# A change to a kernel

A Trainium2 kernel in raw Bass. Each change is traced through the code before it is run; then its result is given, and at the end why.

## The inputs

From the reference program:

~~~python
D_MODEL = 1024
BATCH = 1
SEQ = 512
DEPTH = 2
GRID_W = 64
CTX_LEN = 256
EPS = 1e-6
ROPE_BASE = 10000.0
NEG_INF = -1e30
D_MIX = D_MODEL
GROUP_W = D_MIX // 4
MLA_HEADS = 4
MLA_NOPE = 64
MLA_ROPE = 32
MLA_V = GROUP_W // MLA_HEADS
MLA_Q_RANK = D_MODEL // 4
MLA_KV_RANK = D_MODEL // 8
Q_BLOCK = 128
FN_W = GROUP_W
FN_GROUPS = 4
NA_HEADS = 4
NA_HD = GROUP_W // NA_HEADS
NA_WIN_H = 8
NA_WIN_W = 16
NA_QCOL = 16
NA_KCOL = NA_QCOL + NA_WIN_W
CV_W = GROUP_W
CV_K = 31
D_FF = 4 * D_MODEL
IN_WIDTHS = (MLA_Q_RANK, MLA_KV_RANK, MLA_ROPE, GROUP_W, GROUP_W, GROUP_W, FN_W, 2 * CV_W)
D_IN = MLA_Q_RANK + MLA_KV_RANK + MLA_ROPE + 3 * GROUP_W + FN_W + 2 * CV_W
kernel_name = "hybrid_mla_fnet_natten_conformer_dit"
_drawn_inputs = setup_inputs
def setup_inputs(seed: int = 0) -> dict:
    key = jax.random.key(seed)
    ks = iter(jax.random.split(key, 32))
    def nrm(shape, scale):
        return jax.random.normal(next(ks), shape, jnp.float32) * scale
    def gain(shape):
        return 1.0 + nrm(shape, 0.05)
    L = DEPTH
    return {
        "x": nrm((BATCH, SEQ, D_MODEL), 1.0),
        "c": nrm((BATCH, D_MODEL), 1.0),
        "ctx": nrm((BATCH, CTX_LEN, D_MODEL), 1.0),
        "c_ctx": nrm((D_MODEL,), 1.0),
        "w_mod": nrm((L, D_MODEL, 6 * D_MODEL), 0.5 * D_MODEL ** -0.5),
        "b_mod": nrm((L, 6 * D_MODEL), 0.01),
        "norm1_g": gain((L, D_MODEL)),
        "norm2_g": gain((L, D_MODEL)),
        "w_in": nrm((L, D_MODEL, D_IN), D_MODEL ** -0.5),
        "mla_q_norm": gain((L, MLA_Q_RANK)),
        "mla_w_uq": nrm((L, MLA_Q_RANK, MLA_HEADS * (MLA_NOPE + MLA_ROPE)), MLA_Q_RANK ** -0.5),
        "mla_kv_norm": gain((L, MLA_KV_RANK)),
        "mla_w_ukv": nrm((L, MLA_KV_RANK, MLA_HEADS * (MLA_NOPE + MLA_V)), MLA_KV_RANK ** -0.5),
        "na_rpb": nrm((L, NA_HEADS, 2 * NA_WIN_H - 1, 2 * NA_WIN_W - 1), 0.5),
        "cv_w_dw": nrm((L, CV_K, CV_W), CV_K ** -0.5),
        "cv_b_dw": nrm((L, CV_W), 0.01),
        "cv_ln_g": gain((L, CV_W)),
        "cv_ln_b": nrm((L, CV_W), 0.01),
        "w_out": nrm((L, D_MIX, D_MODEL), D_MIX ** -0.5),
        "w_ff1": nrm((L, D_MODEL, D_FF), D_MODEL ** -0.5),
        "w_ff2": nrm((L, D_FF, D_MODEL), D_FF ** -0.5),
        "final_g": gain((D_MODEL,)),
    }
def setup_inputs(seed=0):
    import zlib
    import numpy as np
    out = dict(_drawn_inputs(seed))
    spreads = {}
    factors = {'ctx': 3.145,
     'b_mod': 2.688,
     'norm1_g': 5.208,
     'mla_q_norm': 8.0,
     'mla_w_uq': 2.798,
     'mla_kv_norm': 8.0,
     'na_rpb': 7.895,
     'cv_b_dw': 8.0,
     'cv_ln_g': 7.353,
     'cv_ln_b': 8.0}
    for name, (base, spread) in spreads.items():
        noise = np.random.default_rng([zlib.crc32(name.encode()), seed]).standard_normal(out[name].shape)
        drawn = base * np.exp(spread * noise) if base else spread * noise
        out[name] = __import__('jax').numpy.asarray(drawn.astype(out[name].dtype))
    for name, factor in factors.items():
        out[name] = (out[name] * factor).astype(out[name].dtype)
    return out
~~~

## The kernel

This version passes the check below. Parts that the changes do not touch are left out, as marked.

~~~python
from contextlib import ExitStack
import concourse.bass as bass
from concourse import mybir
F32 = mybir.dt.float32
F32R = mybir.dt.float32r
ACT = mybir.ActivationFunctionType
ALU = mybir.AluOpType
AX_X = mybir.AxisListType.X
P = 128
D = 1024
KT = D // P
LAT, CTX = 512, 256
T = LAT + CTX
LAYERS = 2
ROWS, COLS = 8, 64
HEADS = 4
HD = 64
FFC = 4
TAPS, HALO = 31, 15
CTX0 = HALO + LAT + HALO
PADW = CTX0 + CTX + 2 * HALO
CONVW = PADW - 2 * HALO
EPS = 1e-6
MLA_SCALE = 96 ** -0.5
# ... lines 25 to 31 left out
PE_ = PF + KT
NPAR = PE_ + 1
SH1, SC1, GT1, SH2, SC2, GT2 = (KT * i for i in range(6))
TILES = ["a0", "g0", "a1", "g1", "kv", "kr", "q0", "q1", "f0", "f1", "nq0", "nq1", "nk0", "nk1", "nv0", "nv1"]
# ... lines 36 to 74 left out
RAWS = 4
# ... lines 76 to 80 left out
NORMS = 2 * LAYERS + 1
BOTH = KT // 2
TAIL = KT + BOTH
def sweeps(k):
    return SWEEPS[0 if k <= 2 else 1]
# ... lines 86 to 91 left out
def trunk(nc, x, panels, mods, par, w_uq, w_ukv, bias, rope, dft, dft_ch, out):
    ctx = ExitStack()
    with ctx:
# ... lines 95 to 107 left out
        ROW = T * 4
        X = new("X", [P, KT, T])
# ... lines 110 to 113 left out
        RAW = new("RAW", [P, RAWS, 1024])
        WLO = at("WLO", [P, RAWS, 1024], F32R, places["RAW"])
        WHI = new("WHI", [P, RAWS, 1024], F32R)
        YPAD = new("YPAD", [P, 2, PADW])
        NAQ = new("NAQ", [P, 2, T])
        NAK = new("NAK", [P, 2, T])
        CACC = new("CACC", [P, 2, CONVW])
# ... lines 121 to 125 left out
        PAR = new("PAR", [P, NPAR])
        MODT = new("MODT", [P, LAYERS, 48, 2])
        AC = new("AC", [P, LAYERS, 2, KT, 2])
        CSILU = new("CSILU", [P, KT, 2])
        MODROW = new("MODROW", [P, 512])
        ACC = new("ACC", [P, 2, 512])
        MT = new("MT", [P, 2, 4])
        NMX = new("NMX", [P, 2, 24])
        SUM = new("SUM", [P, 2, 24])
        RIN = new("RIN", [P, 2, 24])
        assert base + top[0] <= nc.sbuf_usable_end, (base + top[0], nc.sbuf_usable_end)
        MPRO = [at(f"MPRO{c}", [P, MPARTS, 1024], F32, o) for c, o in enumerate(
            [places["CHI"], places["CHI"] + 16384, places["CHI"] + 32768, places["HHI"]])]
        ACCP = at("ACCP", [P, MOD0, 3, 512], F32, places["HLO"])
        h0 = places["HHI"]
        QT = at("QT", [P, HEADS, T], F32, h0)
        KTT = at("KTT", [P, HEADS, T], F32, h0 + 4 * ROW)
# ... lines 143 to 152 left out
        PTN = at("PTN", [P, 3, 4, P], F32, places["YPAD"])
        RSTDC = at("RSTDC", [P, T], F32, l0 + 6 * ROW)
        KVA = at("KVA", [P, T], F32, c0)
        RKV = at("RKV", [P, T], F32, c0 + ROW)
        SQQ = at("SQQ", [P, 2, T], F32, c0 + 2 * ROW)
        AB = [at("AB0", [P, 6, 256], F32, c0 + 2 * ROW), at("AB1", [P, 6, 256], F32, l0 + 2 * ROW)]
        FU = at("FU", [P, 2, T], F32, c0 + 4 * ROW)
        KRT = at("KRT", [P, T], F32, c0 + 6 * ROW)
        ROT = at("ROT", [P, T], F32, c0 + 7 * ROW)
        SQC = at("SQC", [P, 2, T], F32, l0 + 6 * ROW)
        RSTD = at("RSTD", [P, T], F32, places["YPAD"])
        SQA = at("SQA", [P, T], F32, places["YPAD"] + ROW)
        PTC = at("PTC", [P, 2, 2, CTX], F32, places["YPAD"])
        XN = at("XN", [P, 2, T], F32, places["NAQ"])
        HT = at("HT", [P, 2, T], F32, places["NAK"])
        SQ = at("SQ", [P, 2, T], F32, places["CACC"])
# ... lines 169 to 173 left out
        PS = ctx.enter_context(nc.psum_tensor("PS", [P, 8 * 512], F32))
        G = [PS[:, 0:1024], PS[:, 1024:2048]]
        bank = [PS[:, 512 * b:512 * (b + 1)] for b in range(8)]
        STAT = PS[:, 2048:2048 + T]
# ... lines 178 to 180 left out
        def sem(name):
            return ctx.enter_context(nc.semaphore(name))
        raw_in = [sem(f"raw_in{i}") for i in range(RAWS)]
        hi_done, lo_done, w_used = sem("hi_done"), sem("lo_done"), sem("w_used")
        held_done = sem("held_done")
        job_done, pads_ready = sem("job_done"), sem("pads_ready")
        g_free = [sem("g_free0"), sem("g_free1")]
        par_in, x_in, const_in, c_ready, row_zero, ones_set, consts = (
            sem(n) for n in ("par_in", "x_in", "const_in", "c_ready", "row_zero", "ones_set", "consts"))
        mpro_in = [sem(f"mpro_in{c}") for c in range(MOD0)]
        mpro_dve, mpro_pool, mod_step, mod_row, mod_col, mod_diag, mod_part, mod_done = (
# ... lines 192 to 199 stand in the diff
            return ([sem(f"{n}_l{k}") for k in L2] for n in names)
        (bias_in, rope_in, wu_in, in_evac, glu_done, conv_step, kv_stat, kv_ln, kv_rstd, q_stat, q_ln,
         q_rstd, kvn_ready, qn_ready, kr_part, kr_ready, q_nope, q_part, kt_ready,
         dft_used, cat_hi, cat_lo) = per_layer(
            "bias_in", "rope_in", "wu_in", "in_evac", "glu_done", "conv_step", "kv_stat", "kv_ln",
            "kv_rstd", "q_stat", "q_ln", "q_rstd", "kvn_ready", "qn_ready", "kr_part", "kr_ready", "q_nope",
            "q_part", "kt_ready", "dft_used", "cat_hi", "cat_lo")
        dft_in = [[sem(f"dft_in{s}_l{k}") for s in range(2)] for k in L2]
        (mean_done, cen_done, csq_done, var_done, cln_done, crstd_done, cn_done) = per_layer(
            "mean_done", "cen_done", "csq_done", "var_done", "cln_done", "crstd_done", "cn_done")
        def per_att(n):
            return [[sem(f"{n}_{a}_l{k}") for a in ("na", "mla")] for k in L2]
        (s_ready, s_bias, nm_ready, exp_done, ri_ready, pn_ready, t_ready, pt_ready, pt_used) = (
            per_att(n) for n in ("s_ready", "s_bias", "nm_ready", "exp_done", "ri_ready", "pn_ready", "t_ready",
                                 "pt_ready", "pt_used"))
        hid_hi, hid_lo = per_layer("hid_hi", "hid_lo")
        out_ready, out_sent = sem("out_ready"), [sem("out_sent0"), sem("out_sent1")]
        def pcol(l, c, n=1):
            return PAR[:, l * PL + c:l * PL + c + n]
        EPSC = PAR[:, PE_:PE_ + 1]
        def nth(k, g):
            return 2 * (k - 1) + g
# ... lines 222 to 226 left out
        JOBS = [["kn0", "kn1", "kn2", "kn3", "vm0", "vm1", "q0", "q1", "q2", "q3", "vn0", "vn1", "vn2"]
# ... lines 228 to 232 left out
        G_IN.append(G_FF[0] + 64 + BOTH)
# ... lines 234 to 247 left out
        S_RING, T_RING, P_RING = [3, 2], [2, 1], 3
# ... lines 249 to 254 left out
        CAT_ORDER = [6, 7, 4, 5, 2, 3, 0, 1]
# ... lines 256 to 268 left out
        def _(sp):
# ... lines 270 to 292 left out
            for l in L2:
                sp.wait_ge(w_used, ON_PE[P_IN[l]] + 1)
                sp.dma_start(WUQ[:], w_uq[l]).then_inc(wu_in[l], 16)
                sp.dma_start(WUKV[:], w_ukv[l]).then_inc(wu_in[l], 16)
                if l == 0:
# ... lines 298 to 301 left out
                    sp.dma_start(BM[:], bias[1]).then_inc(bias_in[1], 16)
                    sp.dma_start(CS[64:P, :], rope).then_inc(rope_in[1], 16)
# ... lines 304 to 310 left out
            for g, (a, b) in enumerate(sweeps(NORMS - 1)):
# ... lines 312 to 317 left out
        def _(act):
# ... lines 319 to 328 left out
            def square(k, t, n0):
                kt, over = tail_step(k, t)
                a, b = whole(over)
                n = n0 + t
                act.wait_ge(g_free[n % 2], n // 2 + 1)
# ... lines 334 to 347 stand in the diff
                if k:
# ... lines 349 to 361 stand in the diff
                for t in range(TAIL):
                    q = ahead_in_tail(p0, t)
                    if t <= BOTH:
                        split_hi(q % RAWS, q)
                    if t == KT + 1:
                        rstd_sweep(k, 0)
                    if t:
                        square(k, t - 1, n0)
                    if t > KT + 1 and k < NORMS - 1:
                        for kt in range(2):
                            modulate(k, 0, 2 * (t - KT - 2) + kt)
                    if t > KT and q:
                        split_hi(q % RAWS, q)
                square(k, TAIL - 1, n0)
                if k < NORMS - 1:
                    modulate(k, 0, BOTH)
# ... lines 378 to 385 stand in the diff
                if f:
                    act.wait_ge(cat_lo[l], f)
                c = CAT_ORDER[f]
                for a, b, src, func, kw, perm in pieces:
                    for dst in (CTMP[:, a:b], CHI[:, c, a:b]):
                        if perm:
                            dst = dst.rearrange("p (c r) -> p c r", r=ROWS)
                        last = act.activation(dst, src, func, **kw)
                last.then_inc(cat_hi[l], 1)
            def attention(l, a):
                us = units(l, a)
                f = (4, 6)[a]
                def probs(u):
# ... lines 399 to 403 left out
                    act.activation(PEXP[:, u % P_RING, 0:n], s_at(a, u, n), ACT.Exp, bias=NMX[:, a, u:u + 1],
                                   scale=(1.0, MLA_SCALE)[a], accum_out=SUM[:, a, u:u + 1]).then_inc(
                        exp_done[l][a], 1)
                def turned(u):
                    h, q, c = us[u]
                    act.wait_ge(t_ready[l][a], u + 1)
                    if a == 0:
# ... lines 411 to 413 left out
                        dst = PTN[:, u % P_RING, 0:n // P, :]
                        src = t_at(a, u, n).rearrange("p (t q) -> p t q", q=P)
                    else:
# ... lines 417 to 420 left out
                        dst = big[:, :, q * P:(q + 1) * P]
                        src = t_at(a, u, n).rearrange("p (t q) -> p t q", q=P)
                    act.activation(dst, src, ACT.Copy).then_inc(pt_ready[l][a], 1)
# ... lines 424 to 431 left out
                if a == 0:
                    act.wait_ge(conv_step[l], 2 * TAPS)
# ... lines 434 to 440 left out
                    if l == 0 and a == 0 and s % 6 == 4 and s < 24:
                        mod_copy(8 + s // 6)
            def conv_squares(l):
                w = T if l == 0 else LAT
                for ct in range(2):
# ... lines 446 to 459 stand in the diff
                    if l == 0 and ct:
                        mod_copy(6)
                    act.wait_ge(cn_done[l], 2)
                    kw = dict(bias=pcol(l, PLB + ct), scale=pcol(l, PLG + ct))
                    pieces = [(0, LAT, CACC[:, ct, 0:LAT].rearrange("p (r c) -> p c r", r=ROWS), ACT.Silu, kw, True)]
                    if l == 0:
                        pieces.append((LAT, T, CACC[:, ct, CTX0:CTX0 + CTX], ACT.Silu, kw, False))
                    cat_tile(l, ct, pieces)
            act.wait_ge(par_in, 16)
            act.activation(CSILU[:].rearrange("p a b -> p (a b)"), PAR[:, PC:PC + 2 * KT], ACT.Silu).then_inc(c_ready, 1)
            act.wait_ge(x_in, 16)
# ... lines 471 to 482 stand in the diff
                        for kt in range(KT):
                            modulate(0, g, kt)
                for i in range(16):
                    p = P_IN[l] + i
# ... lines 487 to 489 left out
                    wt = width(l, tile)
                    src = G[n % 2][:, 0:wt]
# ... lines 492 to 494 left out
                    free = g_free[n % 2]
                    ct = int(tile[-1]) if tile[-1].isdigit() else 0
                    if tile[0] == "a":
                        act.activation(CACC[:, ct, 0:wt], src, ACT.Copy).then_inc(free, 1)
                    elif tile[0] == "g":
                        if ct:
                            act.wait_ge(glu_done[l], 1)
# ... lines 502 to 525 stand in the diff
                for h in range(HEADS):
                    last = act.activation(KTT[64:96, h, :], KRT[64:96, :], ACT.Copy)
                last.then_inc(kt_ready[l], 1)
                for i, job in enumerate(JOBS[l]):
                    n = G_JOB[l] + i
                    if job[:2] == "ab":
                        continue
                    act.wait_ge(job_done, JD[l] + i + 1)
                    j = int(job[-1])
                    free = g_free[n % 2]
                    if job[:2] == "kn":
                        act.activation(KTT[0:64, j, :], G[n % 2][0:64, 0:T], ACT.Copy).then_inc(free, 1)
                    elif job[0] == "q":
                        act.activation(QT[0:64, j, 0:w], G[n % 2][0:64, 0:w], ACT.Copy).then_inc(q_nope[l], 1)
                    else:
                        V = VM if job[:2] == "vm" else VN
                        act.activation(V[:, 3 * j:3 * j + 3, :].rearrange("p t d -> p (t d)"), G[n % 2][:, 0:T],
                                       ACT.Copy).then_inc(free, 1)
                    if job == "kn3":
                        conv_squares(l)
                    if job == "q0":
                        conv_rstd(l)
                    if l == 0 and i % 6 == 3:
                        mod_copy(MOD0 + i // 6)
                conv_tiles(l)
                slices = 5 if l == 0 else 4
                for s in range(2, slices):
                    act.wait_ge(dft_used[l], s - 1)
                    act.dma_start(DFT[:, s % 2, :], dft[s]).then_inc(dft_in[l][s % 2], 16)
                if l == 0:
                    mod_copy(7)
                for ct in range(2):
                    n = G_DFT[l] + ct
                    act.wait_ge(job_done, JD[l] + len(JOBS[l]) + ct + 1)
                    pieces = [(0, LAT, G[n % 2][:, 0:LAT], ACT.Copy, dict(scale=(LAT * HD) ** -0.5), False)]
                    if l == 0:
                        pieces.append((LAT, T, G[n % 2][:, LAT:T], ACT.Copy, dict(scale=(CTX * HD) ** -0.5), False))
# ... lines 563 to 568 left out
                def chunk(l, j, last_chunk):
                    w = T if l == 0 else LAT
                    for idx, (kind, i) in enumerate(steps_of(l, last_chunk)):
# ... lines 572 to 581 left out
                        if i < KT:
                            act.wait_ge(w_used, j * (2 * KT) + (ON_PE[P_FF[l]] + i + 1))
                            if i >= 2:
                                act.wait_ge(hid_lo[l], j * KT + (i - 1))
# ... lines 586 to 595 left out
        def _(pe):
# ... lines 597 to 634 left out
            def total(k, g):
                a, b = sweeps(k)[g]
                pe.wait_ge(sq_added, (TAIL - 1) * k - (BOTH if g == 0 else 0))
                pe.matmul(STAT[:, a:b], ONES[:], SQA[:, a:b], start=True, stop=True).then_inc(total_done, 1)
            def tail(k, p0, n0):
                for t in range(TAIL):
                    m, over = tail_step(k, t)
# ... lines 642 to 653 stand in the diff
                        total(k, 0)
            def first_two(k, panels_at, n, lo_count, j):
                for g in range(2):
                    for i in range(2):
                        if g == 0:
# ... lines 659 to 662 left out
                        for kt in range(KT):
                            if i == 0:
                                pe.wait_ge(hlo_ready, KT * (2 * k + g) + kt + 1)
                            if k and g == 0 and i == 0 and kt == KT // 2:
                                total(k, 1)
                            mm = three(G[(n + i) % 2], kt, panels_at[i] % RAWS, HHI, HLO, kt, [sweeps(k)[g]],
# ... lines 669 to 671 left out
            def stat(kt):
                pe.wait_ge(sq_ready, kt + 1)
                for a, b in spans(T):
                    mm = pe.matmul(STAT[:, a:b], ONES[:], SQ[:, kt % 2, a:b], start=(kt == 0), stop=(kt == KT - 1))
                mm.then_inc(sq_used, 1)
            def attention(l, a):
                us = units(l, a)
                per, ph = len(us) // 2, len(us) // HEADS
                def scores(u):
# ... lines 681 to 683 left out
                    q0 = (LAT if c else 0) + q * P
                    if a == 0:
# ... lines 686 to 688 left out
                        src = [(o, NAK[hp, h // 2, x0:x1]) for o, x0, x1 in keys]
                    else:
                        lhs = QT[0:96, h, q0:q0 + P]
                        keys = [(0, LAT, T)] if c else [(0, 0, LAT), (LAT, LAT, T)]
                        src = [(o, KTT[0:96, h, x0:x1]) for o, x0, x1 in keys]
# ... lines 694 to 707 left out
                def values(u):
# ... lines 709 to 716 left out
                    dst = av_at(0, int(c))[HD * (h % 2):HD * (h % 2) + HD, q * P:(q + 1) * P]
# ... lines 718 to 767 left out
            def conv_variance(l):
                w = T if l == 0 else LAT
                pe.wait_ge(cen_done[l], 2)
                for ct in range(2):
                    pe.wait_ge(csq_done[l], ct + 1)
                    for a, b in spans(w):
                        mm = pe.matmul(STAT[:, a:b], ONES[:], SQC[:, ct, a:b], start=(ct == 0), stop=(ct == 1))
                mm.then_inc(var_done[l], 1)
# ... lines 776 to 781 left out
            for l in L2:
                w = T if l == 0 else LAT
                k = 2 * l
                for i in range(16):
# ... lines 786 to 794 left out
                    wt = width(l, TILES[i])
                    for kt in range(KT):
                        if l == 1 and i == 0:
                            pe.wait_ge(hlo_ready, KT * 2 * k + kt + 1)
                            if kt == KT // 2:
                                total(2, 1)
                        if l == 1 and wt == T:
                            pe.wait_ge(hlo_ready, KT * (2 * k + 1) + kt + 1)
                        mm = three(G[n % 2], kt, p % RAWS, HHI, HLO, kt, spans(wt), kt == 0, kt == KT - 1)
                    mm.then_inc(w_used, 1)
                    if TILES[i] == "q1":
                        pe.wait_ge(*in_sq(l, "kv"))
                        for a, b in spans(T):
                            mm = pe.matmul(STAT[:, a:b], ONES[:], RKV[:, a:b], start=True, stop=True)
# ... lines 809 to 815 stand in the diff
                        mm.then_inc(q_stat[l], 1)
                conv_mean(l)
                pe.wait_ge(wu_in[l], 32)
                pe.wait_ge(kvn_ready[l], 1)
                for i, job in enumerate(JOBS[l]):
                    n = G_JOB[l] + i
                    j = int(job[-1])
                    pe.wait_ge(g_free[n % 2], n // 2)
                    dst = G[n % 2]
                    if job[:2] == "kn":
                        for a, b in spans(T):
                            mm = pe.matmul(dst[0:64, a:b], WUKV[:, 64 * j:64 * j + 64], KVA[:, a:b], start=True, stop=True)
                    elif job[:2] == "vm":
                        for t in range(3):
                            mm = pe.matmul(dst[:, 256 * t:256 * t + 256], KVA[:, (3 * j + t) * P:(3 * j + t + 1) * P],
                                           WUKV[:, 256:512], start=True, stop=True)
                    elif job[0] == "q":
                        if j == 0:
                            pe.wait_ge(qn_ready[l], 1)
                        for ct in range(2):
                            for a, b in spans(w):
                                mm = pe.matmul(dst[:, a:b], WUQ[:, ct, P * j:P * j + P], QA[:, ct, a:b], start=(ct == 0),
                                               stop=(ct == 1))
                    elif job[:2] == "vn":
# ... lines 840 to 922 left out
        def _(dve):
# ... lines 924 to 927 left out
            def mod_turned(c, src):
                dve.wait_ge(mod_col, c + 1)
                for v in range(2):
                    last = dve.tensor_tensor(MODT[:, 0, 4 * c:4 * c + 4, v], src[:, :, v],
                                             pcol(0, PB + 4 * c, 4), ALU.add)
                last.then_inc(mod_done, 1)
            def mod_finish(l, c, cc):
                dve.wait_ge(mod_col, c + 1)
                for v in range(2):
                    last = dve.tensor_tensor(ACC[:, v, :].rearrange("p (i r) -> p i r", r=P),
                                             MODSUM[v].rearrange("p (i r) -> p i r", r=P),
                                             IDENT[:].unsqueeze(1).broadcast_to([P, 4, P]), ALU.mult)
                last.then_inc(mod_diag, 1)
                dve.wait_ge(mod_diag, cc + 1)
                for v in range(2):
                    last = dve.tensor_reduce(MT[:, v, :], ACC[:, v, :].rearrange("p (i r) -> p i r", r=P), AX_X, ALU.add)
                last.then_inc(mod_part, 1)
                dve.wait_ge(mod_part, cc + 1)
                for v in range(2):
                    last = dve.tensor_tensor(MODT[:, l, bass.ds(4 * cc, 4), v], MT[:, v, :],
                                             PAR[:, bass.ds(l * PL + PB + 4 * cc, 4)], ALU.add)
                last.then_inc(mod_done, 1)
            def mod_partial(p, s, m, j):
# ... lines 951 to 954 left out
                for kk in range(2):
                    for v in range(2):
                        n = 2 * kk + v
                        src = RAW[:, p % RAWS, 512 * kk:512 * (kk + 1)]
                        cs = CSILU[:, 2 * s + kk, v:v + 1]
                        if s == 0 and kk == 0:
                            if v == 0:
                                dve.wait_ge(mod_done, j * 4 + (12 + c))
                            dve.tensor_scalar(ACC[:, v, :], src, cs, None, ALU.mult).then_inc(mod_step, 1)
                        else:
                            dve.wait_ge(mod_step, j * 64 + (4 * m + n - 1))
                            dve.scalar_tensor_tensor(ACC[:, v, :], src, cs, ACC[:, v, :], ALU.mult,
                                                     ALU.add).then_inc(mod_step, 1)
            def coef(l, n):
                for v in range(2):
# ... lines 970 to 977 stand in the diff
            def finished(g, kt):
                a, b = sweeps(NORMS - 1)[g]
                i = KT * g + kt
                if kt == 0:
                    dve.wait_ge(rstd_ready, nth(NORMS - 1, g) + 2)
                if i >= 2:
                    dve.wait_ge(out_sent[kt % 2], 16 * (i // 2))
                dve.scalar_tensor_tensor(OUTT[:, kt % 2, 0:b - a], X[:, kt, a:b], PAR[:, PF + kt:PF + kt + 1],
# ... lines 986 to 992 stand in the diff
                        split_lo(q % RAWS, WEIGHTS[q])
                    m, over = tail_step(k, t)
                    if BOTH <= t < KT:
                        dve.wait_ge(held_done, BOTH * (k - 1) + t - BOTH + 1)
                    else:
                        dve.wait_ge(w_used, ON_PE[p0 + m] + 1)
                    residual(l, m, n0 + t, gate, over)
                    if t > KT + 1:
                        for kt in range(2):
# ... lines 1002 to 1009 stand in the diff
                dve.wait_ge(cat_hi[l], f + 1)
                dve.tensor_tensor(CLO[:, c, 0:w], CTMP[:, 0:w], CHI[:, c, 0:w].bitcast(F32), ALU.subtract).then_inc(
                    cat_lo[l], 1)
            def residual(l, m, n, gate, over):
                for a, b in over:
                    v = int(a == LAT)
                    last = dve.scalar_tensor_tensor(X[:, m, a:b], G[n % 2][:, a:b], MODT[:, l, gate + m, v:v + 1],
                                                    X[:, m, a:b], ALU.mult, ALU.add)
                last.then_inc(g_free[n % 2], 1)
            def attention(l, a):
                us = units(l, a)
                per = len(us) // 2
                def maxima(u):
# ... lines 1023 to 1026 left out
                    if a == 0 and not c:
                        dve.tensor_tensor(S[:, 0:256], S[:, 0:256], BM[:, VARIANT[q], h, :], ALU.add).then_inc(
# ... lines 1029 to 1032 left out
                    else:
                        dve.tensor_reduce(RIN[:, a, u:u + 1], S, AX_X, ALU.max, negate=True).then_inc(s_bias[l][1], 1)
                        dve.wait_ge(s_bias[l][1], u + 1)
                        dve.tensor_scalar(NMX[:, a, u:u + 1], RIN[:, a, u:u + 1], MLA_SCALE, None, ALU.mult).then_inc(
                            nm_ready[l][a], 1)
                def norm(u):
# ... lines 1039 to 1044 left out
                    dve.tensor_scalar(pr, pr, RIN[:, a, u:u + 1], None, ALU.mult).then_inc(pn_ready[l][a], 1)
                if a == 0:
                    dve.wait_ge(bias_in[l], 16)
# ... lines 1048 to 1056 left out
            def glu(l, ct):
# ... lines 1058 to 1062 left out
                last = dve.tensor_tensor(y, CACC[:, ct, 0:LAT].rearrange("p (c r) -> p c r", r=ROWS),
                                         SIG[:, 0:LAT].rearrange("p (c r) -> p c r", r=ROWS), ALU.mult)
                if l == 0:
                    last = dve.tensor_tensor(YPAD[:, ct, CTX0 + HALO:CTX0 + HALO + CTX], CACC[:, ct, LAT:T],
                                             SIG[:, LAT:T], ALU.mult)
                last.then_inc(glu_done[l], 1)
            def conv_tap(l, at):
                ct, tap = CONV_ORDER[at]
                wide = CONVW if l == 0 else LAT
                acc, y = CACC[:, ct, 0:wide], YPAD[:, ct, tap:tap + wide]
                if tap == 0:
                    dve.wait_ge(glu_done[l], ct + 1)
                    dve.tensor_scalar(acc, y, pcol(l, PCW + ct), pcol(l, PCB + ct), ALU.mult, ALU.add).then_inc(
                        conv_step[l], 1)
                else:
                    dve.wait_ge(conv_step[l], CONV_ORDER.index((ct, tap - 1)) + 1)
                    dve.scalar_tensor_tensor(acc, y, pcol(l, PCW + 2 * tap + ct), acc, ALU.mult, ALU.add).then_inc(
                        conv_step[l], 1)
            def conv_center(l):
                w = T if l == 0 else LAT
                dve.wait_ge(mean_done[l], 1)
                for ct in range(2):
                    for a, b in spans(w):
                        s = 0 if a == 0 else CTX0 - LAT
                        y = CACC[:, ct, a + s:b + s]
                        last = dve.scalar_tensor_tensor(y, STAT[:, a:b], -1.0 / 256, y, ALU.mult, ALU.add)
                    last.then_inc(cen_done[l], 1)
            def conv_low(l):
                w = T if l == 0 else LAT
                dve.wait_ge(crstd_done[l], 1)
                for ct in range(2):
                    for a, b in spans(w):
                        s = 0 if a == 0 else CTX0 - LAT
                        y = CACC[:, ct, a + s:b + s]
                        last = dve.tensor_tensor(y, y, RSTDC[:, a:b], ALU.mult)
                    last.then_inc(cn_done[l], 1)
            dve.memset(ONES[:], 1.0).then_inc(ones_set, 1)
# ... lines 1100 to 1106 left out
            for c in range(MOD0):
                dve.wait_ge(mpro_in[c], 16)
                for n, (v, kt) in enumerate(turns):
                    src = MPRO[c][:, kt // 2, 512 * (kt % 2):512 * (kt % 2 + 1)]
                    before = [i for i in range(n) if turns[i][0] == v]
                    if before:
                        dve.wait_ge(mpro_dve, c * len(turns) + before[-1] + 1)
                        dve.scalar_tensor_tensor(ACCP[:, c, v, :], src, CSILU[:, kt, v:v + 1], ACCP[:, c, v, :],
                                                 ALU.mult, ALU.add).then_inc(mpro_dve, 1)
                    else:
                        dve.tensor_scalar(ACCP[:, c, v, :], src, CSILU[:, kt, v:v + 1], None, ALU.mult).then_inc(
                            mpro_dve, 1)
                if c:
                    mod_turned(c - 1, MODCOL)
            for p in range(AHEAD):
                split_lo(p, p)
            mod_turned(MOD0 - 1, MODCOL)
            dve.wait_ge(mod_done, 4)
            coef(0, 0)
            for l in L2:
                w = T if l == 0 else LAT
                k = 2 * l
                if l == 0:
                    dve.wait_ge(rstd_ready, 1)
                    for i in range(2 * KT + 1):
                        if i < 2 * KT:
                            a, b = SWEEPS[0][i // KT]
                            if i >= 2:
                                dve.wait_ge(hhi_ready, i - 1)
# ... lines 1136 to 1141 stand in the diff
                    if i + AHEAD < 16:
                        split_lo((p + AHEAD) % RAWS, WEIGHTS[p + AHEAD])
                    tile, n = TILES[i], G_IN[l] + i
                    if tile in ("a1", "kv"):
                        glu(l, 0 if tile == "a1" else 1)
# ... lines 1147 to 1149 left out
                    if tile == "kr":
                        dve.wait_ge(rope_in[l], 16)
                        dve.wait_ge(w_used, ON_PE[p] + 1)
                        dve.tensor_tensor(KRT[64:96, :], G[n % 2][64:96, 0:T], CS[64:96, :], ALU.mult)
                        dve.tensor_tensor(ROT[64:96, :], G[n % 2][96:128, 0:T], CS[96:128, :], ALU.mult).then_inc(
                            g_free[n % 2], 1)
                        dve.wait_ge(g_free[n % 2], n // 2 + 1)
                        dve.tensor_tensor(KRT[64:96, :], KRT[64:96, :], ROT[64:96, :], ALU.add).then_inc(kr_ready[l], 1)
                    if tile == "f0":
                        dve.wait_ge(kv_rstd[l], 1)
                        dve.scalar_tensor_tensor(KVA[:], KVA[:], pcol(l, PKVN), RKV[:], ALU.mult, ALU.mult).then_inc(
                            kvn_ready[l], 1)
                    if tile == "nq0":
                        dve.wait_ge(q_rstd[l], 1)
                        for ct in range(2):
                            last = dve.scalar_tensor_tensor(QA[:, ct, 0:w], QA[:, ct, 0:w], pcol(l, PQN + ct),
                                                            SQQ[:, 0, 0:w], ALU.mult, ALU.mult)
                        last.then_inc(qn_ready[l], 1)
                conv_center(l)
                for i, job in enumerate(JOBS[l]):
                    n = G_JOB[l] + i
                    j = int(job[-1])
                    if job[0] == "q":
                        dve.wait_ge(q_nope[l], j + 1)
                        if j:
                            dve.wait_ge(q_part[l], 2 * j)
                        dve.tensor_tensor(QT[64:96, j, 0:w], G[n % 2][64:96, 0:w], CS[64:96, 0:w], ALU.mult)
                        dve.tensor_tensor(ROT[64:96, 0:w], G[n % 2][96:128, 0:w], CS[96:128, 0:w], ALU.mult).then_inc(
                            g_free[n % 2], 1)
                        dve.wait_ge(g_free[n % 2], n // 2 + 1)
                        dve.tensor_tensor(QT[64:96, j, 0:w], QT[64:96, j, 0:w], ROT[64:96, 0:w], ALU.add).then_inc(
# ... lines 1181 to 1183 left out
                    elif job[:2] == "ab":
# ... lines 1185 to 1201 left out
                def chunk(l, j, last_chunk):
                    w = T if l == 0 else LAT
                    for idx, (kind, i) in enumerate(steps_of(l, last_chunk)):
# ... lines 1205 to 1215 left out
                        if i < KT:
                            dve.wait_ge(hid_hi[l], j * KT + (i + 1))
                            dve.tensor_tensor(CLO[:, i, 0:w], SQF[:, i % 2, 0:w], CHI[:, i, 0:w].bitcast(F32),
                                              ALU.subtract).then_inc(hid_lo[l], 1)
# ... lines 1220 to 1231 left out
                tail(2 * l + 2, P_LAST[l] + KT, G_FF[l] + 16 * FFC - KT, GT2)
        @block.gpsimd
        def _(pool):
# ... lines 1235 to 1239 left out
            step = 0
            for c in range(MOD0):
                pool.wait_ge(mpro_in[c], 16)
                for n, kt in enumerate(V1_POOL):
                    src = MPRO[c][:, kt // 2, 512 * (kt % 2):512 * (kt % 2 + 1)]
                    dst = ACC[:, 0, :] if n else ACCP[:, c, 2, :]
                    if n:
                        pool.wait_ge(mpro_pool, step)
                    pool.tensor_scalar(dst, src, CSILU[:, kt, 1:2], None, ALU.mult).then_inc(mpro_pool, 1)
                    step += 1
                    if n:
                        pool.wait_ge(mpro_pool, step)
                        pool.tensor_tensor(ACCP[:, c, 2, :], ACCP[:, c, 2, :], dst, ALU.add).then_inc(mpro_pool, 1)
                        step += 1
            def xnorm(k, g, kt):
                a, b = sweeps(k)[g]
                if kt == 0:
# ... lines 1257 to 1262 stand in the diff
                pool.wait_ge(sq_ready, KT + TAIL * (k - 1) + t + 1)
                if t >= 2:
                    pool.wait_ge(sq_added, (TAIL - 1) * (k - 1) + t - 1)
                pool.tensor_tensor(SQA[:, a:b], SQA[:, a:b], SQ[:, t % 2, a:b], ALU.add).then_inc(sq_added, 1)
            def halos(l):
                pool.wait_ge(hlo_ready, 2 * KT * (2 * l + 1))
                pool.memset(YPAD[:], 0.0).then_inc(pads_ready, 1)
            halos(0)
            for k in range(1, NORMS):
                inner = k < NORMS - 1
# ... lines 1273 to 1286 left out
def kernel(**inputs):
# ... lines 1288 to 1298 left out
    kv0, kr0, nq0 = 256, 384, 416
# ... lines 1300 to 1332 left out
    bias = np.empty((LAYERS, P, 3, HEADS, 256), np.float32)
# ... lines 1334 to 1373 left out
~~~

## The check

Each version is built for the chip and then run in the instruction-level simulator with its race detector on. The run must end, and the outputs must be finite and agree with the reference within bounds. A version can fail by a data race, a semaphore race, a deadlock, NaN or inf, wrong values, a read of memory that it has not written, or a refusal by the build. The simulator fills memory that was never written with NaN and refuses most reads of bytes that still belong to an earlier tile.

## Change 1, to the kernel above

~~~diff
--- before.py
+++ after.py
@@ -192,8 +192,8 @@
             sem(n) for n in ("mpro_dve", "mpro_pool", "mod_step", "mod_row", "mod_col", "mod_diag", "mod_part",
                              "mod_done"))
         ac_ready = sem("ac_ready")
-        sq_ready, sq_used, sq_added, total_done, ln_done, rstd_ready, xn_first, xn_ready, hhi_ready, hlo_ready = (
-            sem(n) for n in ("sq_ready", "sq_used", "sq_added", "total_done", "ln_done", "rstd_ready", "xn_first",
+        sq_ready, sq_used, sq_added, total_done, ln_done, rstd_ready, ht_ready, xn_first, xn_ready, hhi_ready, hlo_ready = (
+            sem(n) for n in ("sq_ready", "sq_used", "sq_added", "total_done", "ln_done", "rstd_ready", "ht_ready", "xn_first",
                              "xn_ready", "hhi_ready", "hlo_ready"))
         L2 = range(LAYERS)
         def per_layer(*names):
@@ -334,14 +334,15 @@
                 if t >= 3:
                     act.wait_ge(sq_added, (TAIL - 1) * (k - 1) + t - 2)
                 dst = SQ[:, t % 2, a:b] if t else SQA[:, a:b]
-                act.activation(dst, X[:, kt, a:b], ACT.Square).then_inc(sq_ready, 1)
-            def rstd(a, b, n):
-                act.activation(RSTD[:, a:b], STAT[:, a:b], ACT.Ln, bias=EPSC, scale=1.0 / D).then_inc(ln_done, 1)
-                act.wait_ge(ln_done, n + 1)
-                act.activation(RSTD[:, a:b], RSTD[:, a:b], ACT.Exp, scale=-0.5).then_inc(rstd_ready, 1)
+                act.activation(dst, X[:, kt, a:b], ACT.Square, scale=D ** -0.5).then_inc(sq_ready, 1)
+            def rstd(dst, src, ln, n, done):
+                act.activation(dst, src, ACT.Ln, bias=EPSC).then_inc(ln, 1)
+                act.wait_ge(ln, n)
+                act.activation(dst, dst, ACT.Exp, scale=-0.5).then_inc(done, 1)
             def rstd_sweep(k, g):
+                a, b = sweeps(k)[g]
                 act.wait_ge(total_done, nth(k, g) + 1)
-                rstd(*sweeps(k)[g], nth(k, g) + 1)
+                rstd(RSTD[:, a:b], STAT[:, a:b], ln_done, nth(k, g) + 2, rstd_ready)
             def modulate(k, g, kt):
                 l, n = k // 2, k % 2
                 act.wait_ge(ac_ready, k + 1)
@@ -349,13 +350,10 @@
                     act.wait_ge(xn_ready, KT * nth(k, g) + kt + 1)
                 else:
                     act.wait_ge(xn_first, KT * g + kt + 1)
-                if kt >= 2:
-                    act.wait_ge(hlo_ready, KT * (2 * k + g) + kt - 1)
                 a, b = sweeps(k)[g]
                 v = int(a == LAT)
                 sh = MODT[:, l, (SH1, SH2)[n] + kt, v:v + 1]
                 ac = AC[:, l, n, kt, v:v + 1]
-                act.activation(HT[:, kt % 2, a:b], XN[:, kt % 2, a:b], ACT.Identity, bias=sh, scale=ac)
                 act.activation(HHI[:, kt, a:b], XN[:, kt % 2, a:b], ACT.Identity, bias=sh, scale=ac).then_inc(
                     hhi_ready, 1)
             def tail(k, p0, n0):
@@ -378,8 +376,8 @@
                     modulate(k, 0, BOTH + 1)
                 rstd_sweep(k, 1)
                 if k < NORMS - 1:
-                    modulate(k, 0, KT - 2)
-                    modulate(k, 0, KT - 1)
+                    for kt in range(BOTH + 2, KT):
+                        modulate(k, 0, kt)
                     for kt in range(KT):
                         modulate(k, 1, kt)
             def cat_tile(l, f, pieces):
@@ -446,14 +444,13 @@
                     act.wait_ge(cen_done[l], ct + 1)
                     for a, b in spans(w):
                         s = 0 if a == 0 else CTX0 - LAT
-                        last = act.activation(SQC[:, ct, a:b], CACC[:, ct, a + s:b + s], ACT.Square)
+                        last = act.activation(SQC[:, ct, a:b], CACC[:, ct, a + s:b + s], ACT.Square,
+                                              scale=256 ** -0.5)
                     last.then_inc(csq_done[l], 1)
             def conv_rstd(l):
                 w = T if l == 0 else LAT
                 act.wait_ge(var_done[l], 1)
-                act.activation(RSTDC[:, 0:w], STAT[:, 0:w], ACT.Ln, bias=EPSC, scale=1.0 / 256).then_inc(cln_done[l], 1)
-                act.wait_ge(cln_done[l], 1)
-                act.activation(RSTDC[:, 0:w], RSTDC[:, 0:w], ACT.Exp, scale=-0.5).then_inc(crstd_done[l], 1)
+                rstd(RSTDC[:, 0:w], STAT[:, 0:w], cln_done[l], 1, crstd_done[l])
             def conv_tiles(l):
                 act.wait_ge(q_part[l], 2 * HEADS)
                 for ct in range(2):
@@ -471,12 +468,12 @@
             for kt in range(KT):
                 if kt >= 2:
                     act.wait_ge(sq_used, kt - 1)
-                act.activation(SQ[:, kt % 2, :], X[:, kt, :], ACT.Square).then_inc(sq_ready, 1)
+                act.activation(SQ[:, kt % 2, :], X[:, kt, :], ACT.Square, scale=D ** -0.5).then_inc(sq_ready, 1)
             for l in L2:
                 w = T if l == 0 else LAT
                 if l == 0:
                     act.wait_ge(sq_used, KT)
-                    rstd(0, T, 0)
+                    rstd(RSTD[:], STAT, ln_done, 1, rstd_ready)
                     for p in range(AHEAD):
                         split_hi(p, p)
                     for g in range(2):
@@ -502,24 +499,19 @@
                         act.activation(SIG[:, 0:wt], src, ACT.Sigmoid).then_inc(free, 1)
                     elif tile == "kv":
                         act.activation(KVA[:, 0:wt], src, ACT.Copy)
-                        act.activation(RKV[:, 0:wt], src, ACT.Square).then_inc(free, 1)
+                        act.activation(RKV[:, 0:wt], src, ACT.Square, scale=128 ** -0.5).then_inc(free, 1)
                     elif tile[0] == "q":
                         act.activation(QA[:, ct, 0:wt], src, ACT.Copy)
-                        act.activation(SQQ[:, ct, 0:wt], src, ACT.Square).then_inc(free, 1)
+                        act.activation(SQQ[:, ct, 0:wt], src, ACT.Square, scale=256 ** -0.5).then_inc(free, 1)
                     else:
                         dst, sc = {"f": (FU, 1.0), "nq": (NAQ, NA_SCALE), "nk": (NAK, 1.0), "nv": (NAVT, 1.0)}[tile[:-1]]
                         act.activation(dst[:, ct, 0:wt], src, ACT.Copy, scale=sc).then_inc(free, 1)
                     if tile == "f0":
                         act.wait_ge(kv_stat[l], 1)
-                        act.activation(RKV[:], STAT, ACT.Ln, bias=EPSC, scale=1.0 / 128).then_inc(kv_ln[l], 1)
-                        act.wait_ge(kv_ln[l], 1)
-                        act.activation(RKV[:], RKV[:], ACT.Exp, scale=-0.5).then_inc(kv_rstd[l], 1)
+                        rstd(RKV[:], STAT, kv_ln[l], 1, kv_rstd[l])
                     if tile == "nq0":
                         act.wait_ge(q_stat[l], 1)
-                        rq = SQQ[:, 0, 0:w]
-                        act.activation(rq, STAT[:, 0:w], ACT.Ln, bias=EPSC, scale=1.0 / 256).then_inc(q_ln[l], 1)
-                        act.wait_ge(q_ln[l], 1)
-                        act.activation(rq, rq, ACT.Exp, scale=-0.5).then_inc(q_rstd[l], 1)
+                        rstd(SQQ[:, 0, 0:w], STAT[:, 0:w], q_ln[l], 1, q_rstd[l])
                 for s in range(2):
                     act.dma_start(DFT[:, s, :], dft[s]).then_inc(dft_in[l][s], 16)
                 act.wait_ge(kr_ready[l], 1)
@@ -642,12 +634,11 @@
                     p, n = p0 + m, n0 + t
                     pe.wait_ge(lo_done, WEIGHTS[p] + 1)
                     pe.wait_ge(g_free[n % 2], n // 2)
-                    for f, kt in enumerate(CAT_ORDER):
-                        if t == 0:
-                            if k % 2:
-                                pe.wait_ge(cat_lo[k // 2], f + 1)
-                            elif f == 0:
-                                pe.wait_ge(hid_lo[k // 2 - 1], KT * FFC)
+                    for f, kt in enumerate(CAT_ORDER if k % 2 else range(KT)):
+                        if t == 0 and k % 2:
+                            pe.wait_ge(cat_lo[k // 2], f + 1)
+                        elif t == 0:
+                            pe.wait_ge(hid_lo[k // 2 - 1], KT * (FFC - 1) + f + 1)
                         mm = three(G[n % 2], kt, p % RAWS, CHI, CLO, kt, over, f == 0, f == KT - 1)
                     mm.then_inc(held_done if BOTH <= t < KT else w_used, 1)
                     if t == KT:
@@ -809,7 +800,7 @@
                         mm.then_inc(kv_stat[l], 1)
                     if TILES[i] == "f1":
                         pe.wait_ge(*in_sq(l, "q1"))
-                        pe.wait_ge(kv_ln[l], 1)
+                        pe.wait_ge(kv_rstd[l], 1)
                         for ct in range(2):
                             for a, b in spans(w):
                                 mm = pe.matmul(STAT[:, a:b], ONES[:], SQQ[:, ct, a:b], start=(ct == 0), stop=(ct == 1))
@@ -970,8 +961,19 @@
                     last = dve.scalar_tensor_tensor(AC[:, l, n, :, v], MODT[:, l, (SC1, SC2)[n]:(SC1, SC2)[n] + KT, v], 1.0,
                                                     pcol(l, (PG1, PG2)[n], KT), ALU.add, ALU.mult)
                 last.then_inc(ac_ready, 1)
+            def h_whole(k, g, kt):
+                a, b = sweeps(k)[g]
+                l, n, v = k // 2, k % 2, int(a == LAT)
+                if k:
+                    dve.wait_ge(xn_ready, KT * nth(k, g) + kt + 1)
+                else:
+                    dve.wait_ge(xn_first, KT * g + kt + 1)
+                dve.wait_ge(ac_ready, k + 1)
+                dve.tensor_scalar(HT[:, kt % 2, a:b], XN[:, kt % 2, a:b], AC[:, l, n, kt, v:v + 1],
+                                  MODT[:, l, (SH1, SH2)[n] + kt, v:v + 1], ALU.mult, ALU.add).then_inc(ht_ready, 1)
             def low(k, g, kt):
                 a, b = sweeps(k)[g]
+                dve.wait_ge(ht_ready, KT * (2 * k + g) + kt + 1)
                 dve.wait_ge(hhi_ready, KT * (2 * k + g) + kt + 1)
                 dve.tensor_tensor(HLO[:, kt, a:b], HT[:, kt % 2, a:b], HHI[:, kt, a:b].bitcast(F32),
                                   ALU.subtract).then_inc(hlo_ready, 1)
@@ -986,7 +988,12 @@
                                          RSTD[:, a:b], ALU.mult, ALU.mult).then_inc(out_ready, 1)
             def tail(k, p0, n0, gate):
                 l = (k - 1) // 2
-                step = (lambda g, kt: low(k, g, kt)) if k < NORMS - 1 else finished
+                def step(g, kt):
+                    if k == NORMS - 1:
+                        finished(g, kt)
+                    else:
+                        h_whole(k, g, kt)
+                        low(k, g, kt)
                 for t in range(TAIL):
                     q = ahead_in_tail(p0, t)
                     if t <= BOTH:
@@ -1002,8 +1009,10 @@
                             step(0, 2 * (t - KT - 2) + kt)
                     if t > KT and q:
                         split_lo(q % RAWS, WEIGHTS[q])
-                for g, kt in [(0, kt) for kt in range(BOTH, KT)] + [(1, kt) for kt in range(KT)]:
-                    step(g, kt)
+                for kt in range(BOTH, KT):
+                    step(0, kt)
+                for kt in range(KT):
+                    step(1, kt)
             def cat_low(l, f):
                 w = T if l == 0 else LAT
                 c = CAT_ORDER[f]
@@ -1136,6 +1145,7 @@
                             dve.tensor_tensor(XN[:, i % 2, a:b], X[:, i % KT, a:b], RSTD[:, a:b], ALU.mult).then_inc(
                                 xn_first, 1)
                         if i:
+                            h_whole(0, (i - 1) // KT, (i - 1) % KT)
                             low(0, (i - 1) // KT, (i - 1) % KT)
                 for i in range(16):
                     p = P_IN[l] + i
@@ -1257,6 +1267,7 @@
                     pool.wait_ge(rstd_ready, nth(k, g) + 2)
                 if kt >= 2:
                     pool.wait_ge(hhi_ready, KT * (2 * k + g) + kt - 1)
+                    pool.wait_ge(ht_ready, KT * (2 * k + g) + kt - 1)
                 pool.tensor_tensor(XN[:, kt % 2, a:b], X[:, kt, a:b], RSTD[:, a:b], ALU.mult).then_inc(xn_ready, 1)
             def add_square(k, t):
                 a, b = whole(tail_step(k, t)[1])
~~~

### Trace

1. The diff, in order.
 - A new semaphore `ht_ready`.
 - ACT `square`: scale `D ** -0.5`. `rstd` becomes generic, with `Ln` at scale 1, and `rstd_sweep` passes `nth(k, g) + 2`.
 - `modulate`: the `hlo_ready` wait and the HT write go.
 - ACT `tail`: a loop over `range(BOTH + 2, KT)`.
 - `conv_squares` gains a scale, and `conv_rstd` uses `rstd`. The first squares gain a scale, with `rstd(RSTD[:], STAT, ln_done, 1, rstd_ready)`. The kv and q squares gain scales, and their rstd code uses the helper.
 - PE `tail`: k even uses `range(KT)` and waits `hid_lo` step by step. At f1, `kv_ln` becomes `kv_rstd`.
 - DVE: new `h_whole` writes HT, `low` waits `ht_ready`, and `step` and the first norm call both.
 - Pool `xnorm`: an added `ht_ready` wait.

2. Semaphore count. Printed names give about 41 singles and lists before the per-layer ones, then 44, 4, 14, 36, 4 and 3. That is near 150, and one more stays under the 256 on the core, of which some are reserved, unless the left-out lines hold many.

3. Are the means still right? Each square is now x²/D with D = 1024, so the ONES product is the mean, and `Ln(mean + EPS)` matches the old `Ln(sum/D + EPS)`. kv: 128 ** -0.5 over 128 channels, old factor 1/128. q: 256 ** -0.5 over two tiles, old 1/256. SQC: 256 ** -0.5, old 1/256. `conv_center` keeps -1/256 on unsquared sums. Every printed square feeding a changed `Ln` gained its scale.

4. Do the `ln_done` counts hold? The first norm increments to 1 and waits 1. Norm 1, sweep 0: `nth` = 0, wait 2, the second increment. Norm 4, sweep 1: `nth` = 7, wait 9, the ninth. The old call passed `nth + 1` and waited n + 1, the same. `kv_ln`, `q_ln` and `cln_done` wait 1 each on per-layer semaphores. RSTD[:] and STAT are both [P, 768].

5. `h_whole` operands: HT, XN, AC and MODT are SBUF fp32, and the two pointer scalars share a dtype, as VectorE requires. There is only one tensor input. `tensor_scalar` with mult then add computes XN*AC + SH, the same function as ACT Identity with scale and bias. HHI is the ACT result and HLO = HT - HHI, so a last-bit difference is absorbed in HLO.

6. Who writes AC and MODT before the read? `coef` on DVE increments `ac_ready`, and `h_whole` waits k + 1. Could that wait block its own producer? In the old code `low(k, 0, 0)` waited `hhi_ready`, which ACT gave only after `ac_ready >= k + 1`, so `coef` already stood before that position. `h_whole` stands directly before `low`. It closes.

7. RAW and WAR on HT. `low` waits `ht_ready >= KT*(2k+g)+kt+1`: k=0, g=0, kt=0 gives 1; k=1, g=1, kt=3 gives 28; k=3, g=1, kt=7 gives 64. There are 4 norms × 16 = 64 increments, so the totals agree. Slot reuse at kt=2: `h_whole(2)` overwrites slot 0 read by `low(0)`. Between them `low(1)` waits for `h_whole(1)`, queued after `low(0)` on the strict FIFO of VectorE, so its completion follows that read.

8. XN in the first norm: at i=2 DVE writes slot 0. ACT's read closes through `hhi_ready >= 1`; DVE's read by `h_whole` of element 0 ran at i=1 and `low` waited `ht_ready >= 1`. At i=15 the ACT wait is 14 and element 13 was consumed by DVE at i=14. `h_whole` at i=16 waits `xn_first >= 16`, and 16 were issued.

9. XN on pool: kt=2 waits both semaphores at base + 1, that is, element 0 read by ACT and DVE. kt=7 waits base + 6, element 5. For kt=0 and 1 of sweep 1 the columns differ from sweep 0. Both readers are covered.

10. Does the removed `hlo_ready` wait guard anything else in `modulate`? ACT now writes only HHI[:, kt], a distinct kt each time. XN reuse is guarded by pool. HHI shares bytes with QT and KTT, read before `total_done`, which stands behind `rstd_ready` and `xn_ready`. MPRO[3] in HHI is read by DVE and pool, whose sums feed `mod_turned(MOD0 - 1, ...)`, and that precedes `xn_first`. All close for kt >= 2 as for kt < 2.

11. Could ACT now run past DVE into a buffer that overlaps XN? At l=1 tiles a0 and g0 are LAT wide, and PE needs only sweep 0 of `hlo_ready`. ACT may therefore write CACC and SIG while DVE still reads XN for sweep 1. CACC overlaps SQ, not XN. SIG's placement is in left-out lines, so no overlap is shown. NAQ and NAK are written after kv and kr; tiles of width T wait for `KT*(2k+1)+kt+1`, which follows every `h_whole`. YPAD is zeroed only at `2*KT*(2l+1)`.

12. Deadlock in the tail, TAIL = 12. DVE steps 0 and 1 stand at t=10, 2 and 3 at t=11, 4 to 7 after. Pool `xnorm(2)` needs `h_whole(0)`: that needs `residual(10)` and DVE's t=9 `split_lo`, whose ACT partner follows `square(8)`, which needs additions through t=6. PE's `total(k, 0)` already demanded seven additions. `xnorm(7)` needs `h_whole(5)`, hence `low(4)` and `hhi` of element 4, less than the `hhi` of element 5 it already demanded. PE's `total(k, 1)` waits only for `hlo` of element 4. `residual` waits on PE, and PE only on `g_free` and weights. Pool's interleaving is left out, but the added wait reaches no later pool work.

13. PE tail, k even: `low` increments `hid_lo` for CLO[:, i] in order of i. The last chunk gives 25 for i=0 up to 32 for i=7. The new wait is 8*3+f+1 with kt = f: 25 covers kt=0, 28 covers kt=3, 32 covers kt=7. Each increment follows `hid_hi`, so CHI is covered too. k odd keeps CAT_ORDER with `cat_lo`. Accumulation starts at f=0 and stops at f=7 in both. The earlier start writes G[n % 2] after `g_free[n % 2] >= n // 2`, and the other G half is in different PSUM banks. X changes only in DVE's `residual`, after the hidden work.

14. `kv_rstd` instead of `kv_ln` at f1: `Exp` follows `Ln` on ACT, so STAT is already read. ACT reaches it at f0 needing `kv_stat`, issued by PE at q1; no cycle arises.

15. The riskiest new access is DVE's read of XN in `h_whole` against the next write of that slot. In the pool phases `pool.wait_ge(ht_ready, KT * (2 * k + g) + kt - 1)` closes it. The remaining doubt is SIG's address and pool's unseen order. No printed line gives a fault, so the forecast is a pass.

Verdict before the run: it passes the check (chance of passing: 83 in 100).

### Result

The version passed the check.

## Why change 1 passed

A near version produced NaN or inf:

~~~text
NonfiniteError: dt.float32@PS_set:[[4096, 128], [1, 768]]_acted has 51 nonfinite elements, 0.0518798828125%
~~~

From that version to this one (the hunks that bear on the fault; 12 others are left out):

~~~diff
--- before.py
+++ after.py
@@ -336,4 +336,12 @@
                 dst = SQ[:, t % 2, a:b] if t else SQA[:, a:b]
                 act.activation(dst, X[:, kt, a:b], ACT.Square, scale=D ** -0.5).then_inc(sq_ready, 1)
+            def rstd(dst, src, ln, n, done):
+                act.activation(dst, src, ACT.Ln, bias=EPSC).then_inc(ln, 1)
+                act.wait_ge(ln, n)
+                act.activation(dst, dst, ACT.Exp, scale=-0.5).then_inc(done, 1)
+            def rstd_sweep(k, g):
+                a, b = sweeps(k)[g]
+                act.wait_ge(total_done, nth(k, g) + 1)
+                rstd(RSTD[:, a:b], STAT[:, a:b], ln_done, nth(k, g) + 2, rstd_ready)
             def modulate(k, g, kt):
                 l, n = k // 2, k % 2
@@ -934,10 +962,4 @@
                                                     pcol(l, (PG1, PG2)[n], KT), ALU.add, ALU.mult)
                 last.then_inc(ac_ready, 1)
-            def rstd(dst, src, done, n):
-                dve.tensor_scalar(dst, src, EPS, -0.5, ALU.add, ALU.max).then_inc(done, n)
-            def rstd_sweep(k, g):
-                a, b = sweeps(k)[g]
-                dve.wait_ge(total_done, nth(k, g) + 1)
-                rstd(RSTD[:, a:b], STAT[:, a:b], rstd_ready, 1)
             def h_whole(k, g, kt):
                 a, b = sweeps(k)[g]
~~~

The easiest place to break was the meaning of the norm factor. The printed lines compute exp(-0.5 · ln(mean + EPS)):

`act.activation(dst, src, ACT.Ln, bias=EPSC)` then `act.activation(dst, dst, ACT.Exp, scale=-0.5)`.

The squares carry `D ** -0.5`, `128 ** -0.5` or `256 ** -0.5`, so the ONES product is already a mean, and the result is the reciprocal root.

The near version's helper was `dve.tensor_scalar(dst, src, EPS, -0.5, ALU.add, ALU.max)`. A mean of squares is never negative, so the max with -0.5 does nothing and the helper returns mean + EPS. Each norm then multiplies by the mean square instead of dividing by its root, and the layers feed that growth back. The message reports 51 nonfinite elements in the `_acted` values of a 128 by 768 view of `PS_set`: 51 / 98304 is 0.0518798828125%. It names no instruction; growth past fp32 range is the likely route.

The deciding rule is arithmetic in the code. The new HT path also holds: `h_whole` signals `ht_ready`, `low` waits for that element, and Pool waits `ht_ready` before it reuses an XN slot.

On a chip. No chip run of this version is shown, and a pass in the simulator leaves that open.

The trace in hindsight. The forecast was right. Steps 3 and 4 decide the norm arithmetic and its counts; steps 7 to 9 decide HT and XN.

Step 13 names the wrong producer: `low` increments `hlo_ready`, while `hid_lo` is incremented by the subtraction into `CLO[:, i, 0:w]` in the DVE's `chunk`. The counts 25 to 32 are those of that `chunk` line.

Step 12 has two false statements. "PE's `total(k, 1)` waits only for `hlo` of element 4": `total` also waits `sq_added` at 11k. "PE only on `g_free` and weights": `total(k, 0)` stands in that tail and waits `sq_added` at 11k - 4, and at t = 0 the tail also waits `cat_lo` or `hid_lo`. None of these waits forms a cycle.

Step 2's "about 41" is 42 without `ht_ready` and 43 with it, if MOD0 is 4.

Step 11 rested on the left-out `width` and SIG's place, and step 12 on Pool's left-out order; the pass settles those doubts for the simulator only.

To carry over. When several norms are folded into one rstd helper, work out the value it returns from its operators, and match its scale to every square that feeds it.
